# A change to a kernel

A Trainium2 kernel in Tile. Each change is traced through the code before it is run; then its result is given, and at the end why.

## The inputs

From the reference program:

~~~python
D_MODEL = 2048
BATCH = 1
SEQ = 512
DEPTH = 1
MIX_WIDTH = D_MODEL
GROUP_WIDTH = MIX_WIDTH // 2
ML_HEADS = 4
ML_HEAD_DIM = GROUP_WIDTH // ML_HEADS
RET_HEADS = 4
RET_HEAD_DIM = GROUP_WIDTH // RET_HEADS
SB_HEADS = 16
SB_HEAD_DIM = D_MODEL // SB_HEADS
CHUNK = 128
Q_BLOCK = 128
CONV_WIDTH = 4
FFN_HIDDEN = -(-8 * D_MODEL // (3 * 256)) * 256
IN0_WIDTH = 8 * GROUP_WIDTH + 2 * ML_HEADS
ROPE_BASE = 10000.0
EPS = 1e-6
kernel_name = "hybrid_mlstm_retention_stickbreaking_block"
_drawn_inputs = setup_inputs
def setup_inputs(seed: int = 0) -> dict:
    key = jax.random.key(seed)
    ks = jax.random.split(key, 24)
    f32 = jnp.float32
    dense = lambda k, fi, fo: jax.random.normal(k, (fi, fo), f32) * (fi ** -0.5)
    gain = lambda k, n: 1.0 + 0.02 * jax.random.normal(k, (n,), f32)
    b_gates0 = jnp.concatenate([
        0.1 * jax.random.normal(ks[3], (ML_HEADS,), f32),
        jnp.linspace(3.0, 6.0, ML_HEADS, dtype=f32) + 0.1 * jax.random.normal(ks[4], (ML_HEADS,), f32),
    ])
    return {
        "x": jax.random.normal(ks[0], (BATCH, SEQ, D_MODEL), f32),
        "norm_mix0": gain(ks[1], D_MODEL),
        "w_in0": dense(ks[2], D_MODEL, IN0_WIDTH),
        "b_gates0": b_gates0,
        "w_conv0": jax.random.normal(ks[5], (CONV_WIDTH, 2 * GROUP_WIDTH), f32) * (CONV_WIDTH ** -0.5),
        "g_ml0": gain(ks[6], GROUP_WIDTH),
        "g_ret0": gain(ks[7], GROUP_WIDTH),
        "w_out0": dense(ks[8], MIX_WIDTH, D_MODEL),
        "norm_ffn0": gain(ks[9], D_MODEL),
        "w_gu0": dense(ks[10], D_MODEL, 2 * FFN_HIDDEN),
        "w_down0": dense(ks[11], FFN_HIDDEN, D_MODEL),
        "norm_mix1": gain(ks[12], D_MODEL),
        "w_qkv1": dense(ks[13], D_MODEL, 3 * D_MODEL),
        "w_out1": dense(ks[14], D_MODEL, D_MODEL),
        "norm_ffn1": gain(ks[15], D_MODEL),
        "w_gu1": dense(ks[16], D_MODEL, 2 * FFN_HIDDEN),
        "w_down1": dense(ks[17], FFN_HIDDEN, D_MODEL),
        "final_norm": gain(ks[18], D_MODEL),
    }
def setup_inputs(seed=0):
    import zlib
    import numpy as np
    out = dict(_drawn_inputs(seed))
    spreads = {}
    factors = {'g_ml0': 7.412, 'g_ret0': 7.071, 'norm_ffn0': 4.227, 'final_norm': 2.843}
    for name, (base, spread) in spreads.items():
        noise = np.random.default_rng([zlib.crc32(name.encode()), seed]).standard_normal(out[name].shape)
        drawn = base * np.exp(spread * noise) if base else spread * noise
        out[name] = __import__('jax').numpy.asarray(drawn.astype(out[name].dtype))
    for name, factor in factors.items():
        out[name] = (out[name] * factor).astype(out[name].dtype)
    return out
~~~

## The kernel

This version passes the check below. Parts that the changes do not touch are left out, as marked.

~~~python
# ... lines 1 to 3 stand in the diff
import concourse.bass as bass
import concourse.tile as tile
from concourse import mybir
from concourse._compat import with_exitstack
from concourse.bass_utils import run_bass_kernel_spmd
from concourse.masks import make_identity
F32 = mybir.dt.float32
F32R = mybir.dt.float32r
AF = mybir.ActivationFunctionType
ALU = mybir.AluOpType
P = 128
D = 2048
T = 512
KT = D // P
GW = 1024
NH = 4
HD = 256
CH = 128
NC = T // CH
CONV = 4
WOFF = (0, 512, 896, 1152, 1280)
FF = 5632
FT = FF // P
EPS = 1e-6
MASKED = 1.0e30
WU = 1024
HT = T // 2
@with_exitstack
def trunk(ctx: ExitStack, tc: tile.TileContext, xT, w_in, w_gate, w_out, w_gu, w_down, w_pairs,
          vec, b_gates, w_conv, cs, mask, decay, outT):
    nc = tc.nc
    const = ctx.enter_context(tc.tile_pool(name="const", bufs=1))
    wp = ctx.enter_context(tc.tile_pool(name="wp", bufs=3))
    dram = ctx.enter_context(tc.tile_pool(name="dram", bufs=1, space=bass.MemoryType.DRAM))
    rp = ctx.enter_context(tc.tile_pool(name="rp", bufs=10, side="right"))
    accs = []
    ident = const.tile([P, P], F32, name="ident")
    make_identity(nc, ident)
    ones = const.tile([P, P], F32, name="ones")
    nc.vector.memset(ones, 1.0)
    small = const.tile([P, 2 * NC], F32, name="small")
    mhalf, bg = small[:, 0:NC], small[0:36, NC:NC + 1]
    nc.vector.memset(mhalf, -0.5)
    gv = const.tile([P, 64], F32, name="gv")
    warm = const.tile([P, NC], F32, name="warm")
    nc.scalar.copy(warm, mhalf)
    def r4(shape, dtype=F32):
        return rp.tile(shape, dtype, name="r4")
    pairs = []
    def res(m):
        return pairs[m % 8][:, m // 8, :]
    def weight(src):
# ... lines 56 to 64 stand in the diff
    def mm3(acc, wh, wl, xh, xl, first, last):
        nc.tensor.matmul(acc, wh, xh, start=first, stop=False)
        nc.tensor.matmul(acc, wh, xl, start=False, stop=False)
        nc.tensor.matmul(acc, wl, xh, start=False, stop=last)
    def halves(pool, t, bufs):
        hi = pool.tile([P, T], F32R, name="hi", bufs=bufs)
        lo = pool.tile([P, T], F32R, name="lo", bufs=bufs)
        nc.scalar.copy(hi, t)
        nc.vector.tensor_tensor(out=lo, in0=t, in1=hi.bitcast(F32), op=ALU.subtract)
        return hi, lo
    def acc_tile():
        return accs[-1].tile([P, T], F32, name="mm", bufs=3 if len(accs) == 1 else 4)
    def rms(work, psp, squares, n=NC, copy=True, aux_bufs=1):
        col = psp.tile([P, n], F32, name="aux", bufs=aux_bufs)
        for c in range(n):
            for i, sq in enumerate(squares):
                nc.tensor.matmul(col[:, c:c + 1], sq[:, c * P:(c + 1) * P], ones[:, 0:1], start=(c + i == 0),
                                 stop=(c == n - 1 and i == len(squares) - 1), skip_group_check=True)
        rs = const.tile([P, n], F32, name="rs")
        nc.vector.tensor_scalar(out=rs, in0=col, scalar1=1.0 / D, scalar2=EPS, op0=ALU.mult, op1=ALU.add)
        nc.gpsimd.tensor_tensor(out=rs, in0=rs, in1=mhalf[:, 0:n], op=ALU.pow)
        diag = work([P, n, P])
        for c in range(n):
            nc.vector.tensor_scalar_mul(diag[:, c, :], ident, rs[:, c:c + 1])
        row = psp.tile([P, n * P], F32, name="aux", bufs=aux_bufs)
        nc.tensor.matmul(row, ones, diag.rearrange("p c n -> p (c n)"), start=True, stop=True)
        if not copy:
            return row, rs
        rb = const.tile([P, n * P], F32, name="rb")
        nc.scalar.copy(rb, row)
        return rb, rs
    def repeated(row, n):
        return bass.AP(row.tensor, row.offset, [row.ap[0], [0, n], [1, T]])
    def residual_gemm(src, parts, after=None, steps=range(KT // 2)):
        for q in steps:
            wh, wl = weight(src[q])
            wh = wh.rearrange("p (n k c) -> p n k c", n=2, k=4)
            wl = wl.rearrange("p (n k c) -> p n k c", n=2, k=4)
            for n in range(2):
                acc = acc_tile()
                for k in range(4):
                    mm3(acc, wh[:, n, k, :], wl[:, n, k, :], parts[k][0], parts[k][1], k == 0, k == 3)
                r = res(q + 8 * n)
                nc.vector.tensor_add(r, r, acc)
# ... lines 109 to 115 stand in the diff
            nc.scalar.copy(out[:, :, 0, :], src)
            nc.vector.tensor_tensor(out=out[:, :, 1, :], in0=src, in1=out[:, :, 0, :].bitcast(F32), op=ALU.subtract)
        def sums(q):
            a21, a11, a22, a12 = (ts[q][:, i, :] for i in range(4))
            s = r4([P, 4, HT])
            s1, s2, s3, s4 = (s[:, i, :] for i in range(4))
            nc.vector.tensor_sub(s1, a21, a22)
            nc.vector.tensor_sub(s2, s1, a11)
            nc.vector.tensor_sub(s3, a11, a21)
            nc.vector.tensor_add(s4, a12, s2)
            two(cbs[q][:, 0:4], s)
        def combine(q, x):
            t = x.rearrange("p n (h t) -> p (n h) t", h=2) if g0 is None else r4([P, 4, HT])
            for n in range(0 if g0 is None else 2):
                g = gv[:, g0 + q + 8 * n:g0 + q + 8 * n + 1]
                half = t[:, 2 * n:2 * n + 2, :].rearrange("p h t -> p (h t)")
                if lag > 1 and n == 1:
                    nc.vector.tensor_scalar_mul(half, x[:, n, :], g)
                else:
                    nc.scalar.activation(half, x[:, n, :], AF.Copy, scale=g)
            cb = pool.tile([P, 7, 2, HT], F32R, name="cb")
            two(cb[:, first:7], t[:, first - 3:4, :])
            cbs.append(cb)
            ts.append(t)
            take(q)
            if q >= lag:
                sums(q - lag)
            if g0 is not None:
                sq = r4([P, 2, T])
                nc.scalar.activation(sq, x, AF.Square)
                if q == 0:
                    nc.gpsimd.tensor_tensor(out=total, in0=sq[:, 0, :], in1=sq[:, 1, :], op=ALU.add)
# ... lines 148 to 163 stand in the diff
                nc.tensor.matmul(acc, wh[:, ks], cbs[k][:, c, :, :], start=(first and k == 0), stop=last,
                                 skip_group_check=not first)
# ... lines 166 to 175 stand in the diff
        b21 = block(0, 1, r4([P, WU]) if j == 1 else wp.tile([P, WU], F32, name="raw"))
        b12 = block(1, 0, r4([P, WU]))
        b22 = block(1, 1, r4([P, WU]))
        a, b, c = (psp.tile([P, 2, HT], F32, name=n) for n in ("a", "b", "c"))
# ... lines 180 to 194 stand in the diff
        product(a, split(t2), S2, False)
        nc.scalar.copy(two[:, 1], a)
        t4 = added(t2, b21)
        product(c, split(q1), S1, True)
        nc.scalar.copy(two[:, 0], c)
        t3 = added(b12, b22)
        if between is not None:
            between()
        product(a, split(t3), S3, False)
        nc.vector.tensor_sub(two[:, 0], two[:, 0], a)
        product(c, split(b22), S4, False)
        nc.vector.tensor_sub(two[:, 1], c, two[:, 1])
        product(a, split(t4), A22, False)
        nc.scalar.copy(one[:, 0], a)
        yield
# ... lines 210 to 220 stand in the diff
            if j > 0:
                next(steps[j - 1], None)
            next(step)
        next(step, None)
    def by_half(row):
        return bass.AP(row.tensor, row.offset, [row.ap[0], [HT, 2], [1, HT]])
    xq = xT.rearrange("(n q p) t -> q p n t", n=2, p=P)
    pd = dram.tile([32, P, 2, T], F32, name="pd")
    rows = dram.tile([2, NH, T], F32, name="rows")
    with ExitStack() as proj:
        cbp = proj.enter_context(tc.tile_pool(name="cb0", bufs=KT // 2))
        ep = proj.enter_context(tc.tile_pool(name="ep0", bufs=4, side="right"))
        psp = proj.enter_context(tc.tile_pool(name="ps0", bufs=2, space=bass.MemoryType.PSUM))
        order = [24, 25, 26, 27, 16, 0, 4, 20, 8, 1, 5, 17, 2, 9, 6, 21, 3, 10, 18, 7, 28, 11, 22, 29, 30, 19, 31, 12, 23, 13, 14, 15]
        gacc = psp.tile([P, T], F32, name="aux")
        gw = const.tile([P, KT, 2 * NH], F32, name="gw")
        bv = []
        cols = []
        def gate_weight(s):
            raw = ep.tile([P, WU], F32, name="e4")
            nc.gpsimd.memset(raw, 0.0)
            rv = raw.rearrange("p (k c) -> p k c", c=P)
            ks = slice(s * KT // 2, (s + 1) * KT // 2)
            for i in range(2):
                nc.gpsimd.tensor_copy(rv[:, :, 32 * i:32 * i + NH], gw[:, ks, i * NH:(i + 1) * NH])
            both = ep.tile([P, KT // 2, P], F32R, name="e4")
            nc.scalar.copy(both, rv)
            nc.vector.tensor_tensor(out=both[:, :, 64:100], in0=rv[:, :, 0:36], in1=both[:, :, 0:36].bitcast(F32),
                                    op=ALU.subtract)
            bv.append(both)
        plain = order[0:2]
        pacc = [psp.tile([P, T], F32, name=n) for n in ("c", "c", "a", "b")]
        wq = []
        def products(q):
            if q == 0:
                for s in range(2):
                    gate_weight(s)
            wh, wl = (w.rearrange("p (n s c) -> p n s c", s=2, c=P) for w in wq[q])
            for s in range(2):
                xh, xl = (cbs[q][:, S4 + 2 * s:S4 + 2 * s + 2, i, :] for i in range(2))
                first, last = q + s == 0, q == KT // 2 - 1 and s == 1
                for n, acc in enumerate(pacc):
                    mm3(acc, wh[:, n, s, :], wl[:, n, s, :], xh, xl, first, last)
                for x in (xh, xl):
                    nc.tensor.matmul(gacc, bv[s][:, q, :], x, start=first and x is xh, stop=last and x is xl)
        total, cbs, combine = combinations(cbp, 0, products, 2, S4)
        nc.sync.dma_start(out=gv, in_=vec)
        for q in range(KT // 2):
            x = r4([P, 2, T])
            nc.sync.dma_start(out=x, in_=xq[q])
            raw = wp.tile([P, WU], F32, name="raw")
            nc.sync.dma_start(out=raw.rearrange("p (n c) -> p n c", c=P),
                              in_=w_in[plain[0]:plain[1] + 1, :, :, :, q * P:(q + 1) * P]
                              .rearrange("n i s p c -> p (n i s) c"))
            if q == 0:
# ... lines 276 to 295 stand in the diff
        def gates():
            space = [r4([36, 2, T]) for _ in range(3)]
# ... lines 298 to 303 stand in the diff
                                    scalar2=None, op0=ALU.add)
            nc.scalar.copy(f, fr[32:32 + NH, :])
            nc.scalar.activation(e, f, AF.Abs)
            nc.scalar.activation(e, e, AF.Exp, scale=-1.0)
            nc.vector.tensor_scalar_add(u, e, 1.0)
            nc.scalar.activation(lg, u, AF.Ln)
            nc.vector.scalar_tensor_tensor(out=d, in0=u, scalar=-1.0, in1=e, op0=ALU.add, op1=ALU.subtract)
            nc.vector.reciprocal(u, u)
            nc.vector.tensor_mul(d, d, u)
            nc.vector.tensor_sub(lg, lg, d)
            lf = e
            nc.vector.scalar_tensor_tensor(out=lf, in0=f, scalar=0.0, in1=lg, op0=ALU.min, op1=ALU.subtract)
            b, c, m = f, u, lg
            carry = const.tile([NH, NC + 1], F32, name="carry", tag="warm")
            nc.vector.memset(carry, 0.0)
            nc.gpsimd.memset(st, 0.0)
            for i in range(NC):
                s = slice(i * CH, (i + 1) * CH)
                last = slice((i + 1) * CH - 1, (i + 1) * CH)
                nc.vector.tensor_tensor_scan(out=b[:, s], data0=ones[0:NH, :], data1=lf[:, s], initial=0.0,
                                             op0=ALU.mult, op1=ALU.add)
                nc.vector.tensor_sub(c[:, s], ig[:, s], b[:, s])
                nc.vector.tensor_tensor_scan(out=m[:, s], data0=c[:, s], data1=c[:, s],
                                             initial=carry[:, i:i + 1], op0=ALU.max, op1=ALU.max)
                nc.vector.tensor_add(carry[:, i + 1:i + 2], b[:, last], m[:, last])
            nc.vector.tensor_copy(st[0:NH, :], c)
            bm = d
            nc.vector.tensor_add(bm, b, m)
            nc.scalar.activation(st[32:32 + NH, :], bm, AF.Exp, scale=-1.0)
            nc.sync.dma_start(out=rows[0], in_=m)
            nc.sync.dma_start(out=rows[1], in_=b)
            tp = psp.tile([P, T], F32, name="aux")
            for i in range(NC):
                nc.tensor.transpose(out=tp[:, i * P:i * P + 36], in_=st[:, i * CH:(i + 1) * CH],
                                    identity=ident[0:36, 0:36])
            cols.append(const.tile([P, NC, 2, NH], F32, name="cols", tag="gw"))
            tv = tp.rearrange("p (i c) -> p i c", i=NC)
            for n in range(2):
                nc.vector.tensor_copy(cols[0][:, :, n, :], tv[:, :, 32 * n:32 * n + NH])
        def stored(n):
            kind = n // 4
            def store(e, t):
                nc.sync.dma_start(out=pd[n, :, e, :].rearrange("p (h t) -> p h t", h=2), in_=t)
# ... lines 347 to 352 stand in the diff
                    nc.vector.tensor_mul(v, y, sin)
                    nc.vector.tensor_sub(u, u, v)
                    nc.vector.tensor_mul(x, x, sin)
                    nc.vector.tensor_mul(y, y, cos)
                    nc.vector.tensor_add(y, y, x)
                    x = u
                elif kind not in (2, 6):
                    for t in (x, y):
                        nc.vector.tensor_mul(t, t, norm[0])
                        if kind in (3, 7):
                            nc.scalar.activation(t, t, AF.Sigmoid if kind == 3 else AF.Silu)
# ... lines 364 to 372 stand in the diff
    yp = held.enter_context(tc.tile_pool(name="yp", bufs=4, side="right", reuse_waits="tile"))
    psh = held.enter_context(tc.tile_pool(name="psh", bufs=1, space=bass.MemoryType.PSUM, reuse_waits="tile"))
    accs.append(psh)
    with ExitStack() as mix:
        hp = mix.enter_context(tc.tile_pool(name="hp", bufs=1, reuse_waits="tile"))
        ahead = {}
        for n in (20, 16, 24):
            ahead[n] = r4([P, 2, T])
            nc.sync.dma_start(out=ahead[n], in_=pd[n])
        def load(n):
            if n in ahead:
                return ahead[n]
            t = hp.tile([P, 2, T], F32, name="ld", bufs=4)
            nc.sync.dma_start(out=t, in_=pd[n])
            return t
        def values(n):
            vt = load(n)
            v = hp.tile([P, NC, HD + 1], F32, name="v", bufs=2)
            nc.gpsimd.memset(v[:, :, HD:HD + 1], 1.0)
            for e in range(2):
                tp = psh.tile([P, T], F32, name="tp", bufs=2)
# ... lines 394 to 399 left out
        def two_parts(t, name):
            hi, lo = (hp.tile([P, 2, T], F32R, name=name + x, bufs=2) for x in "hl")
            nc.scalar.copy(hi, t)
            nc.vector.tensor_tensor(out=lo, in0=t, in1=hi.bitcast(F32), op=ALU.subtract)
            return hi, lo
# ... lines 405 to 416 left out
        def scores(qT, kT, weigh):
            w = hp.tile([P, WOFF[NC]], F32, name="w", bufs=2)
            for i in range(NC):
                ks, l0 = slice(i * CH, (i + 1) * CH), min(i, NC - 2) * CH
                sc = psh.tile([P, T], F32, name="tp", bufs=2)
                for e in range(2):
                    mm3(sc[:, l0:T], kT[0][:, e, ks], kT[1][:, e, ks], qT[0][:, e, l0:T], qT[1][:, e, l0:T],
# ... lines 424 to 426 left out
        def sums(w, v, take, width):
            for j in range(NC):
# ... lines 429 to 432 left out
                take(j, num)
        def finish(h, hn, g0, gate, pool):
            parts = []
            for e in range(2):
# ... lines 437 to 440 left out
                g = g0 + 2 * h + e
                nc.vector.scalar_tensor_tensor(out=y, in0=tp, scalar=gv[:, g:g + 1], in1=gate[:, e, :],
                                               op0=ALU.mult, op1=ALU.mult)
                parts.append(halves(pool, y, 4))
            return parts
        def mlstm_head(h, pool, out):
# ... lines 447 to 453 left out
            mb = bass.AP(mask_sb.tensor, mask_sb.offset, [mask_sb.ap[0], [0, NC], mask_sb.ap[1]])
            nc.vector.tensor_tensor(out=dm, in0=bc[:, 0, :].rearrange("p (i l) -> p i l", i=NC), in1=mb, op=ALU.add)
            def weigh(i, w, sc):
                bias = cols[:, i, 0, h:h + 1]
                for j in range(i, NC):
                    src = dm[:, i, :] if j == i else bc[:, 0, j * CH:(j + 1) * CH]
                    nc.scalar.activation(w[:, (j - i) * CH:(j - i + 1) * CH], src, AF.Exp, scale=-1.0, bias=bias)
                    if j < NC - 1:
                        nxt = hp.tile([P, 1], F32, name="bias", bufs=4)
                        nc.vector.tensor_add(nxt, bias, bc[:, 1, (j + 1) * CH - 1:(j + 1) * CH])
                        bias = nxt
                nc.vector.scalar_tensor_tensor(out=w, in0=sc, scalar=HD ** -0.5, in1=w, op0=ALU.mult, op1=ALU.mult)
            w = scores(qT, kT, weigh)
            yield
# ... lines 468 to 470 left out
            def take(i, num):
# ... lines 472 to 478 left out
            sums(w, v, take, HD + 1)
# ... lines 480 to 483 left out
            yield
            out.extend(finish(h, hn, 48, ga, pool))
        def retention_head(h, pool, out):
# ... lines 487 to 495 left out
            yield
# ... lines 497 to 499 left out
            def take(i, num):
                bs = hp.tile([P, 6], F32, name="bs", bufs=2)
                nc.vector.bn_stats(out=bs, in_=num[:, 0:HD])
                nc.scalar.copy(hn[:, i, :], num[:, 0:HD])
                nc.vector.bn_aggr(out=mv[:, i, :], in_=bs)
            sums(w, v, take, HD)
# ... lines 506 to 511 left out
            yield
            out.extend(finish(h, hn, 56, ga, pool))
        mask_sb = hp.tile([P, CH], F32, name="mask_sb", bufs=1)
        wc = hp.tile([P, CONV, KT], F32, name="wc", bufs=1)
        parts = [[] for _ in range(4)]
        heads = [retention_head(h, (hp, yp)[h // 2], parts[h // 2]) for h in range(NH)]
        heads += [mlstm_head(h, (hp, yp)[h // 2], parts[2 + h // 2]) for h in range(NH)]
        def go(h):
            if h < len(heads):
                next(heads[h], None)
        def load_residual():
            nc.sync.dma_start(out=mask_sb, in_=mask)
            nc.sync.dma_start(out=wc, in_=w_conv)
            for q in range(KT // 2):
                pairs.append(r4([P, 2, T]))
                nc.sync.dma_start(out=pairs[q], in_=xq[q])
        fill = iter([(n, q) for n in range(3) for q in range(KT // 2)])
        FILL = (0, 0, 2, 3, 3, 5, 3, 4, 4)
        go(0)
        for h in range(len(heads) + 1):
# ... lines 532 to 537 left out
            for _ in range(FILL[h]):
                n, q = next(fill)
                residual_gemm(w_out[(2, 3, 0)[n]], parts[n], steps=[q])
        fourth = parts[3]
    resd = dram.tile([KT // 2, P, 2, T], F32, name="resd")
    hd = dram.tile([FT, P, T], F32, name="hd")
    with ExitStack() as gu:
        cbp = gu.enter_context(tc.tile_pool(name="cb1", bufs=KT // 2, reuse_waits="tile"))
        def spill(q):
            nc.sync.dma_start(out=resd[q], in_=pairs[q])
        total, cbs, combine = combinations(cbp, 16, spill)
        residual_gemm(w_out[1], fourth, after=lambda q: combine(q, pairs[q]))
        held.close()
        ep = gu.enter_context(tc.tile_pool(name="ep1", bufs=4, side="right", reuse_waits="tile"))
        psf = gu.enter_context(tc.tile_pool(name="psf", bufs=2, space=bass.MemoryType.PSUM, reuse_waits="tile"))
        norm = []
        def hidden(j):
            def done(gate, up):
                gate, up = gate[:, :, 0, :], up[:, :, 0, :]
                nc.vector.tensor_mul(gate, gate, by_half(norm[0]))
                nc.scalar.activation(gate, gate, AF.Silu)
                nc.vector.tensor_mul(up, up, by_half(norm[0]))
                nc.vector.tensor_mul(up, up, gate)
                nc.sync.dma_start(out=hd[j].rearrange("p (h t) -> p h t", h=2), in_=up)
# ... lines 562 to 569 stand in the diff
                nc.sync.dma_start(out=raw, in_=hd[i:i + 2].rearrange("j p t -> p j t"))
# ... lines 571 to 660 stand in the diff
    inv = f(10000.0) ** (-np.arange(0, HD, 2, dtype=f) / f(HD))
    ang = np.arange(T, dtype=f)[:, None] * inv[None, :]
    cs = np.stack([np.cos(ang).T, np.sin(ang).T], axis=1).astype(f)
    log_g = np.log(f(1.0) - f(2.0) ** (f(-5.0) - f(2.0) * np.arange(NH, dtype=f))).astype(f)
    pos = np.arange(CH, dtype=f)
    diff = pos[None, :] - pos[:, None]
    dist = np.arange(T, dtype=f)[None, :] - pos[:, None]
    dec = np.where(dist >= 0, np.exp(np.maximum(dist, 0)[None] * log_g[:, None, None]), 0.0) * f(HD ** -0.5)
    mask = np.where(diff >= 0, 0.0, MASKED).astype(f)
    return dict(cs=cs, mask=mask, decay=dec.astype(f))
def _lay_out(i):
    c = np.ascontiguousarray
    def k_major(w):
        k, n = w.shape
        return w.reshape(k // P, P, n // P, P)
    def grouped(w):
        k, n = w.shape
# ... lines 678 to 685 stand in the diff
    tiles = c(k_major(w_in[:, :8 * GW]).reshape(2, 8, P, 64, P).transpose(3, 0, 2, 1, 4)).reshape(64, 2, P, WU)
    gu = k_major(w_gu).reshape(2, 8, P, 2, FT, P)
    vec = np.concatenate([np.asarray(i[n]).reshape(-1, P) for n in ("norm_mix0", "norm_ffn0", "final_norm", "g_ml0", "g_ret0")])
    return dict(
        xT=c(np.asarray(i["x"])[0].T),
        w_in=tiles.reshape(32, 2, 2, P, WU),
        w_gate=c(w_in[:, 8 * GW:].reshape(KT, P, 2 * NH).transpose(1, 0, 2)),
# ... lines 693 to 699 stand in the diff
    )
def kernel(**inputs):
    arrays = {**_lay_out(inputs), **_tables()}
    nc = bacc.Bacc("TRN2", target_bir_lowering=False, num_devices=1)
    args = {n: nc.dram_tensor(f"in_{n}", a.shape, mybir.dt.from_np(a.dtype), kind="ExternalInput").ap()
            for n, a in arrays.items()}
    outT = nc.dram_tensor("outT", (D, T), F32, kind="ExternalOutput").ap()
    with tile.TileContext(nc) as tc:
        trunk(tc, outT=outT, **args)
    r = run_bass_kernel_spmd(nc, [{f"in_{n}": a for n, a in arrays.items()}], core_ids=[0])
    return np.ascontiguousarray(r.results[0]["outT"].T)[None]
~~~

## The check

Each version is built for the chip and then run in the instruction-level simulator with its race detector on. The run must end, and the outputs must be finite and agree with the reference within bounds. A version can fail by a data race, a semaphore race, a deadlock, NaN or inf, wrong values, a read of memory that it has not written, or a refusal by the build. The simulator fills memory that was never written with NaN and refuses most reads of bytes that still belong to an earlier tile. Tile gives a tile its slot at its first write; tiles of one tag take their slots in the order in which the code first writes them, while other ready work may be reordered; a deadlock over slots is found when the kernel is built.

## Change 1, to the kernel above

~~~diff
--- before.py
+++ after.py
@@ -1,3 +1,4 @@
+import itertools
 from contextlib import ExitStack
 import numpy as np
 import concourse.bacc as bacc
@@ -56,9 +57,11 @@
         raw = wp.tile([P, WU], F32, name="raw")
         nc.sync.dma_start(out=raw, in_=src)
         return split(raw)
+    more = itertools.repeat(None)
     def split(raw, hi=None, lo=None):
         if hi is None:
-            hi, lo = wp.tile([P, WU], F32R, name="whi"), wp.tile([P, WU], F32R, name="wlo")
+            hi, lo = next(more) or (wp.tile([P, WU], F32R, name=n) for n in ("whi", "wlo"))
+            hi, lo = hi[:, 0:raw.shape[1]], lo[:, 0:raw.shape[1]]
         nc.scalar.copy(hi, raw)
         nc.vector.tensor_tensor(out=lo, in0=raw, in1=hi.bitcast(F32), op=ALU.subtract)
         return hi, lo
@@ -109,7 +112,7 @@
             if after is not None:
                 after(q)
     S1, S2, S3, S4, A11, A22, A12 = range(7)
-    def combinations(pool, g0, take, lag=1, first=A11):
+    def combinations(pool, g0, take, lag=1, first=A11, n_pairs=KT // 2):
         total = None if g0 is None else const.tile([P, T], F32, name="total", tag="rb")
         cbs, ts = [], []
         def two(out, src):
@@ -148,16 +151,17 @@
                 else:
                     for n in range(2):
                         nc.gpsimd.tensor_tensor(out=total, in0=total, in1=sq[:, n, :], op=ALU.add)
-            if q == KT // 2 - 1:
+            if q == n_pairs - 1:
                 for late in range(q + 1 - lag, q + 1):
                     sums(late)
         return total, cbs, combine
-    def strassen(j, src, cbs, ep, psp, done, between=None, ahead=None):
-        def product(acc, w, c, first, ks=range(KT // 2)):
+    def strassen(j, src, cbs, ep, psp, done, between=None):
+        n_k = len(cbs)
+        def product(acc, w, c, first, ks=range(n_k)):
             wh, wl = w
             for k in ks:
                 ks = slice(k * P, (k + 1) * P)
-                last = k == KT // 2 - 1
+                last = k == n_k - 1
                 small = (acc[:, 0, :], wl[:, ks], cbs[k][:, c, 0, :])
                 if last:
                     nc.tensor.matmul(*small, start=False, stop=False, skip_group_check=not first)
@@ -166,10 +170,11 @@
                 if not last:
                     nc.tensor.matmul(*small, start=False, stop=False, skip_group_check=not first)
         def block(i, s, raw):
+            raw = raw[:, 0:n_k * P]
             nc.sync.dma_start(out=raw, in_=src[i, s])
             return raw
         def added(x, y):
-            t = r4([P, WU])
+            t = r4([P, WU])[:, 0:n_k * P]
             nc.vector.tensor_add(t, x, y)
             return t
         b11 = block(0, 0, wp.tile([P, WU], F32, name="raw"))
@@ -180,15 +185,13 @@
         one = ep.tile([P, 2, 2, HT], F32, name="e4")
         two = ep.tile([P, 2, 2, HT], F32, name="e4")
         wa, wb = split(b11), split(b21)
-        last = KT // 2 - 1 if j == 0 else KT // 2
+        last = n_k - 1 if j == 0 else n_k
         product(a, wa, A11, True, range(last))
         product(b, wb, A12, True, range(last))
-        product(a, wa, A11, True, range(last, KT // 2))
+        product(a, wa, A11, True, range(last, n_k))
         nc.scalar.copy(one[:, 1], a)
-        product(b, wb, A12, True, range(last, KT // 2))
+        product(b, wb, A12, True, range(last, n_k))
         yield
-        if ahead is not None:
-            ahead()
         nc.vector.tensor_add(one[:, 1], one[:, 1], b)
         q1 = added(b11, b12)
         t2 = added(q1, b22)
@@ -210,11 +213,13 @@
         for x in (two, one):
             nc.vector.tensor_add(x[:, :, 0, :], x[:, :, 0, :], x[:, :, 1, :])
         done(one, two)
-    def all_pairs(pairs_of_tiles, cbs, ep, psp, between):
-        steps = [strassen(j, src, cbs, ep, psp, done, between.get(j), *ahead)
-                 for j, (src, done, *ahead) in enumerate(pairs_of_tiles)]
+    def all_pairs(pairs_of_tiles, cbs, ep, psp, between, primed=None):
+        steps = [strassen(j, src, cbs, ep, psp, done, between.get(j))
+                 for j, (src, done) in enumerate(pairs_of_tiles)]
         for step in steps[:2]:
             next(step)
+        if primed is not None:
+            primed()
         for j, step in enumerate(steps):
             if j > 1:
                 next(step)
@@ -276,20 +281,11 @@
                 nc.sync.dma_start(out=gw, in_=w_gate)
             wq.append(split(raw))
             combine(q, x)
-        plain_out = [[ep.tile([P, 2, 2, HT], F32, name="e4") for _ in range(2)] for _ in plain]
-        for n, acc in enumerate(pacc):
-            nc.scalar.copy(plain_out[n // 2][n % 2][:, :, 0, :], acc.rearrange("p (h t) -> p h t", h=2))
-        gsum = r4([P, T])[0:36]
-        nc.scalar.copy(gsum, gacc[64:100])
-        nc.vector.tensor_add(gsum, gsum, gacc[0:36])
-        cst = r4([P, 2, T])
-        nc.sync.dma_start(out=cst, in_=cs)
-        nc.sync.dma_start(out=bg[0:NH, :], in_=b_gates[0:NH, :])
-        nc.sync.dma_start(out=bg[32:32 + NH, :], in_=b_gates[NH:2 * NH, :])
-        norm = []
+        norm, gate_rows = [], []
         def normalise():
             rb, rs = rms(r4, psp, [total], aux_bufs=2)
             norm.extend((by_half(rb), rs))
+            gsum, cst = gate_rows
             for e in range(2):
                 nc.vector.tensor_mul(cst[:, e, :], cst[:, e, :], rb)
             nc.vector.tensor_mul(gsum, gsum, rb[0:36, :])
@@ -298,6 +294,7 @@
             st = space[0][:, 0, :]
             e, u, lg, d, f = (x[0:NH, n, :] for x, n in ((space[0], 1), (space[1], 0), (space[1], 1),
                                                          (space[2], 0), (space[2], 1)))
+            gsum = gate_rows[0]
             fr, ig = gsum, gsum[0:NH, :]
             nc.vector.tensor_scalar(out=ig, in0=ig, scalar1=bg[0:NH, :], scalar2=None, op0=ALU.add)
             nc.vector.tensor_scalar(out=fr[32:32 + NH, :], in0=fr[32:32 + NH, :], scalar1=bg[32:32 + NH, :],
@@ -347,6 +344,7 @@
             def done(one, two):
                 x, y = one[:, :, 0, :], two[:, :, 0, :]
                 if kind in (4, 5):
+                    cst = gate_rows[1]
                     cos, sin = by_half(cst[:, 0, :]), by_half(cst[:, 1, :])
                     u, v = one[:, :, 1, :], two[:, :, 1, :]
                     nc.vector.tensor_mul(u, x, cos)
@@ -364,9 +362,21 @@
                 store(0, x)
                 store(1, y)
             return done
-        for n, out in zip(plain, plain_out):
-            stored(n)(*out)
-        all_pairs([(w_in[n], stored(n)) for n in order[2:]], cbs, ep, psp, {0: normalise})
+        def plain_done():
+            plain_out = [[ep.tile([P, 2, 2, HT], F32, name="e4") for _ in range(2)] for _ in plain]
+            for n, acc in enumerate(pacc):
+                nc.scalar.copy(plain_out[n // 2][n % 2][:, :, 0, :], acc.rearrange("p (h t) -> p h t", h=2))
+            gsum = r4([P, T])[0:36]
+            nc.scalar.copy(gsum, gacc[64:100])
+            nc.vector.tensor_add(gsum, gsum, gacc[0:36])
+            cst = r4([P, 2, T])
+            nc.sync.dma_start(out=cst, in_=cs)
+            nc.sync.dma_start(out=bg[0:NH, :], in_=b_gates[0:NH, :])
+            nc.sync.dma_start(out=bg[32:32 + NH, :], in_=b_gates[NH:2 * NH, :])
+            for n, out in zip(plain, plain_out):
+                stored(n)(*out)
+            gate_rows.extend((gsum, cst))
+        all_pairs([(w_in[n], stored(n)) for n in order[2:]], cbs, ep, psp, {0: normalise}, plain_done)
         gates()
     rs, cols = norm[1], cols[0]
     held = ExitStack()
@@ -562,8 +572,8 @@
             return done
         all_pairs([(w_gu[j], hidden(j)) for j in range(FT)], cbs, ep, psf,
                   {0: lambda: norm.extend(rms(r4, psf, [total]))})
-        yd = [dram.tile([KT // 2, P, 2, T], F32, name="yd%d" % i) for i in range(4)]
-        def plainly(g, out):
+        sums = [dram.tile([KT // 2, P, 2, T], F32, name="sum%d" % i) for i in range(4)]
+        def parts_of(g):
             parts = []
             for i in range(4 * g, 4 * g + 4, 2):
                 raw, hi, lo = r4([P, 2, T]), r4([P, 2, T], F32R), r4([P, 2, T], F32R)
@@ -571,90 +581,119 @@
                 nc.scalar.copy(hi, raw)
                 nc.vector.tensor_tensor(out=lo, in0=raw, in1=hi.bitcast(F32), op=ALU.subtract)
                 parts += [(hi[:, e, :], lo[:, e, :]) for e in range(2)]
-            _, cbs, combine = combinations(cbp, None, lambda q: None)
+            return parts
+        def plainly(g, src, out):
+            parts = parts_of(g)
+            _, cbs, combine = combinations(cbp, None, lambda q: None, n_pairs=6)
             for q in range(KT // 2):
-                x = ep.tile([P, 2, T], F32, name="e4")
-                nc.sync.dma_start(out=x, in_=hd[4 * g + 4 + q:4 * g + 13 + q:8].rearrange("j p t -> p j t"))
+                if q < 6:
+                    x = ep.tile([P, 2, T], F32, name="e4")
+                    nc.sync.dma_start(out=x, in_=hd[4 * g + 4 + q:4 * g + 11 + q:6].rearrange("j p t -> p j t"))
+                r = r4([P, 2, T])
+                nc.sync.dma_start(out=r, in_=src[q])
                 wh, wl = (w.rearrange("p (n k c) -> p n k c", n=2, k=4) for w in weight(w_down[g][q]))
-                y = r4([P, 2, T])
                 for n in range(2):
                     acc = psf.tile([P, T], F32, name="abc"[(2 * q + n) % 3])
                     for k in range(4):
                         mm3(acc, wh[:, n, k, :], wl[:, n, k, :], parts[k][0], parts[k][1], k == 0, k == 3)
-                    nc.scalar.copy(y[:, n, :], acc)
-                nc.sync.dma_start(out=out[q], in_=y)
-                combine(q, x)
+                    nc.vector.tensor_add(r[:, n, :], r[:, n, :], acc)
+                nc.sync.dma_start(out=out[q], in_=r)
+                if q < 6:
+                    combine(q, x)
             return cbs
-        def added_up(q, a, b, out):
-            r = []
-            def ahead():
-                for src in (a, b):
-                    r.append(r4([P, 2, T]))
-                    nc.sync.dma_start(out=r[-1], in_=src[q])
+        def kept_sum(out):
             def done(one, two):
-                for x in r:
-                    for n, t in enumerate((one[:, :, 0, :], two[:, :, 0, :])):
-                        nc.vector.tensor_add(t, t, x[:, n, :].rearrange("p (h t) -> p h t", h=2))
                 for n, t in enumerate((one[:, :, 0, :], two[:, :, 0, :])):
-                    nc.sync.dma_start(out=out[q][:, n, :].rearrange("p (h t) -> p h t", h=2), in_=t)
-            return done, ahead
-        for i, (a, b) in enumerate(((resd, yd[0]), (yd[1], yd[2]))):
-            cbs = plainly(5 * i, yd[2 * i])
-            all_pairs([(w_pairs[i, q], *added_up(q, a, b, yd[2 * i + 1])) for q in range(KT // 2)], cbs, ep, psf, {})
+                    nc.sync.dma_start(out=out[:, n, :].rearrange("p (h t) -> p h t", h=2), in_=t)
+            return done
+        for i, src in enumerate((resd, sums[0])):
+            cbs = plainly(4 * i, src, sums[2 * i])
+            his, los = (cbp.tile([P, 3, WU], F32R, name="cb") for _ in range(2))
+            more = itertools.cycle([w for n in range(3) for w in (None, (his[:, n], los[:, n]))])
+            all_pairs([(w_pairs[i, q], kept_sum(sums[2 * i + 1][q])) for q in range(KT // 2)], cbs, ep, psf, {})
+            more = itertools.repeat(None)
+        parts = parts_of(8)
     with ExitStack() as down:
         dp = down.enter_context(tc.tile_pool(name="dp", bufs=2, reuse_waits="tile"))
         ep = down.enter_context(tc.tile_pool(name="ep2", bufs=4, side="right", reuse_waits="tile"))
         psd = down.enter_context(tc.tile_pool(name="psd", bufs=1, space=bass.MemoryType.PSUM, reuse_waits="tile"))
-        raw = dp.tile([P, 4, T], F32, name="hr", bufs=1)
-        parts = dp.tile([P, 4, 2, 2, HT], F32R, name="hs", bufs=1)
-        nc.sync.dma_start(out=raw, in_=hd[FT - 4:FT].rearrange("j p t -> p j t"))
-        src, hi, lo = raw.rearrange("p j (x t) -> p j x t", x=2), parts[:, :, :, 0, :], parts[:, :, :, 1, :]
-        nc.scalar.copy(hi, src)
-        nc.vector.tensor_tensor(out=lo, in0=src, in1=hi.bitcast(F32), op=ALU.subtract)
+        accs.append(psd)
+        for q in range(KT // 2):
+            pairs[q] = dp.tile([P, 2, T], F32, name="res", bufs=8)
+            nc.sync.dma_start(out=pairs[q], in_=sums[2][q])
+        def group(g):
+            raw = dp.tile([P, 4, T], F32, name="hr", bufs=1)
+            both = dp.tile([P, 4, 2, T], F32R, name="hs")
+            nc.sync.dma_start(out=raw, in_=hd[4 * g:4 * g + 4].rearrange("j p t -> p j t"))
+            if g < FT // 4 - 1:
+                src, hi, lo = raw, both[:, :, 0, :], both[:, :, 1, :]
+            else:
+                both = both.rearrange("p j x (h t) -> p j x h t", h=2)
+                src, hi, lo = raw.rearrange("p j (x t) -> p j x t", x=2), both[:, :, :, 0, :], both[:, :, :, 1, :]
+            nc.scalar.copy(hi, src)
+            nc.vector.tensor_tensor(out=lo, in0=src, in1=hi.bitcast(F32), op=ALU.subtract)
+            return [(hi[:, e], lo[:, e]) for e in range(4)] if g < FT // 4 - 1 else both
         kept = []
-        for q in range(KT // 2):
+        def keep(q):
             raw = wp.tile([P, WU], F32, name="raw")
             nc.sync.dma_start(out=raw, in_=w_down[FT // 4 - 1][q])
-            pairs[q] = dp.tile([P, 2, T], F32, name="res", bufs=8)
-            nc.sync.dma_start(out=pairs[q], in_=yd[3][q])
             if q < 5:
                 hi, lo = r4([P, WU], F32R), r4([P, WU], F32R)
             else:
                 hi, lo = (dp.tile([P, WU], F32R, name="kept", bufs=6) for _ in range(2))
             kept.append(split(raw, hi, lo))
+        def add_sum(i, q):
+            x = ep.tile([P, 2, T], F32, name="e4")
+            nc.sync.dma_start(out=x, in_=sums[i][q])
+            nc.vector.tensor_add(pairs[q], pairs[q], x)
+        def last_sum(q):
+            keep(q)
+            add_sum(3, q)
+        nxt = group(9)
+        residual_gemm(w_down[8], parts, lambda q: add_sum(1, q))
+        parts, nxt = nxt, group(10)
+        residual_gemm(w_down[9], parts, last_sum)
+        parts = nxt
         ov = outT.rearrange("(n q p) t -> q p n t", n=2, p=P)
         for hf in range(2):
             ts = slice(hf * HT, (hf + 1) * HT)
-            total = ep.tile([P, 2, HT], F32, name="e4")
+            squares = []
             def after(q):
                 r = pairs[q][:, :, ts]
-                sq = total if q == 0 else ep.tile([P, 2, HT], F32, name="e4")
+                sq = ep.tile([P, 2, HT], F32, name="e4")
                 nc.scalar.activation(sq, r, AF.Square)
                 for n in range(2):
                     m = q + 8 * n
                     nc.scalar.activation(res(m)[:, ts], res(m)[:, ts], AF.Copy, scale=gv[:, 32 + m:33 + m])
-                if q > 0:
-                    nc.vector.tensor_add(total, total, sq)
+                if 0 < q < KT // 2 - 1:
+                    nc.vector.tensor_add(squares[0], squares[0], sq)
+                else:
+                    squares.append(sq)
             for q in range(KT // 2):
                 wh, wl = (w.rearrange("p (n k c) -> p n k c", n=2, k=4) for w in kept[q])
                 for n in range(2):
                     acc = psd.tile([P, 2, HT], F32, name="mm", bufs=4)
+                    r = res(q + 8 * n)[:, ts]
                     for k in range(4):
-                        small = (acc[:, 0, :], wl[:, n, k, :], parts[:, k, hf, 0, :])
+                        x = parts[:, k, hf]
+                        if hf == 1:
+                            mm3(acc[:, 0, :], wh[:, n, k, :], wl[:, n, k, :], x[:, 0], x[:, 1], k == 0, k == 3)
+                            continue
+                        small = (acc[:, 0, :], wl[:, n, k, :], x[:, 0])
                         if k == 3:
                             nc.tensor.matmul(*small, start=False, stop=False)
-                        nc.tensor.matmul(acc, wh[:, n, k, :], parts[:, k, hf], start=(k == 0), stop=(k == 3))
+                        nc.tensor.matmul(acc, wh[:, n, k, :], x, start=(k == 0), stop=(k == 3))
                         if k < 3:
                             nc.tensor.matmul(*small, start=False, stop=False)
-                    r = res(q + 8 * n)[:, ts]
-                    for i in range(2):
+                    for i in range(2 - hf):
                         nc.vector.tensor_add(r, r, acc[:, i, :])
                 after(q)
-            row, _ = rms(lambda shape: ep.tile(shape, F32, name="e4"), psd, [total[:, n, :] for n in range(2)], 2, False)
+            row, _ = rms(lambda shape: ep.tile(shape, F32, name="e4"), psd,
+                         [sq[:, n, :] for sq in squares for n in range(2)], 2, False)
+            row = bass.AP(row.tensor, row.offset, [row.ap[0], [0, 2], row.ap[1]])
             for q in range(KT // 2):
-                o = dp.tile([P, 2, HT], F32, name="o", bufs=4)
-                for n in range(2):
-                    nc.vector.tensor_mul(o[:, n, :], pairs[q][:, n, ts], row)
+                o = dp.tile([P, 2, HT], F32, name="o", bufs=8)
+                nc.vector.tensor_mul(o, pairs[q][:, :, ts], row)
                 nc.sync.dma_start(out=ov[q][:, :, ts], in_=o)
 def _tables():
     f = np.float32
@@ -678,8 +717,8 @@
         v = w.reshape(k // 512, 4, P, 2, n // 256, P)
         return c(v.transpose(0, 4, 2, 3, 1, 5)).reshape(k // 512, n // 256, P, WU)
     def paired(w):
-        v = w.reshape(2, 8, P, 2, 8, P)
-        return c(v.transpose(4, 3, 0, 2, 1, 5)).reshape(8, 2, 2, P, WU)
+        v = w.reshape(2, 6, P, 2, 8, P)
+        return c(v.transpose(4, 3, 0, 2, 1, 5)).reshape(8, 2, 2, P, 6 * P)
     w_in = np.asarray(i["w_in0"])
     w_gu = np.asarray(i["w_gu0"])
     w_down = np.asarray(i["w_down0"])
@@ -693,7 +732,7 @@
         w_out=grouped(np.asarray(i["w_out0"])),
         w_gu=c(gu.transpose(4, 3, 0, 2, 1, 5)).reshape(FT, 2, 2, P, WU),
         w_down=grouped(w_down),
-        w_pairs=np.stack([paired(w_down[k * P:(k + 16) * P]) for k in (4, 24)]),
+        w_pairs=np.stack([paired(w_down[k * P:(k + 12) * P]) for k in (4, 20)]),
         vec=c(vec.T),
         b_gates=c(np.asarray(i["b_gates0"]).reshape(2 * NH, 1)),
         w_conv=c(np.asarray(i["w_conv0"]).reshape(CONV, KT, P).transpose(2, 0, 1)),
~~~

### Trace

1. The hunks in order.
   - Import of `itertools`. `split` draws its destination from `more` and slices it to the width of `raw`.
   - `combinations` gains `n_pairs`. `strassen` takes `n_k = len(cbs)`, loses `ahead`, and narrows `block` and `added`.
   - `all_pairs` gains `primed`, called after the first stages of steps 0 and 1.
   - In the projection, the `plain_out` copies, `gsum`, `cst` and the gate bias loads move from before `all_pairs` into `plain_done`, passed as `primed`. This touches tag `e4` of `ep0` and tags `a`, `b`, `c`, `aux` of `ps0`.
   - Down projection: `sums` replaces `yd`; `plainly` reads a running sum and uses six pairs; the Strassen steps after it use spare `cb` tiles as weight halves.
   - Tail: groups 8 and 9 go through `residual_gemm`, group 10 by halves, and the squares list changes.
   - Host: `paired` uses 6 blocks, and `w_pairs` starts at 4 and 20.

2. `split`. Does the name `more` resolve and does the unpacking work? `more = itertools.repeat(None)` is bound in `trunk` before any call, and the later `more = itertools.cycle(...)` is in the same function scope, so the closure sees it. `next(more) or (... for n in ("whi", "wlo"))` unpacks a two-item generator when None comes out. For the plain phase `raw.shape[1]` is 1024, so the slice is the whole tile.

3. Strassen with `n_k`. In the projection, `cbs` is returned by `combinations` and has 8 entries when `all_pairs` runs; generators read `len(cbs)` at their first `next`, after filling. With six pairs, the last `k` is 5, and `raw[:, 0:768]` matches `w_pairs` rows of `6 * P`. Closed.

4. `plain_done` and names. `gate_rows` is filled by `plain_done` before step 0 resumes, and `normalise` runs as `between` in step 0's second stage, so `gsum, cst = gate_rows` has two items. `gates()` and kinds 4 and 5 read it later still. No name is read before it is bound.

5. PSUM slots around the moved copies. `ps0` has `bufs=2`. The four accumulators are `pacc = [... for n in ("c", "c", "a", "b")]`, so tag `c` has both slots taken, tag `a` one, and tag `b` one. They are first written in `products(0)`. Step 0 then takes `a, b, c` tiles: its first stage writes `a` (call it a0) in the second `a` slot and `b` (b0) in the second `b` slot. Its `c` is not written in the first stage. Step 1's first stage does `product(a, wa, A11, True, ...)` on the third `a` tile, a1. Which slot can a1 have? Only that of `pacc[2]`, once its reader has run, or that of a0, once step 0 has finished with it.

6. When does a0 let go? Step 0's second stage writes it again: `product(a, split(t2), S2, False)`, then S3, then A22, the last read being `nc.scalar.copy(one[:, 0], a)`. Between them stand `nc.scalar.copy(two[:, 1], a)` and the writes into `two[:, 0]`. So a0 is released only after the first write of step 0's `two`.

7. When does `pacc[2]` let go? Its only reader is now in `plain_done`: `nc.scalar.copy(plain_out[n // 2][n % 2][:, :, 0, :], ...)` with n = 2, which is the first write of `plain_out[1][0]`, a tile of tag `e4` in `ep0`.

8. Order of first writes in tag `e4` (4 slots). The code writes: raw and `both` of gate weight 0, raw and `both` of gate weight 1; then, in step 0's first stage, `nc.scalar.copy(one[:, 1], a)` writes one0; in step 1's first stage the same line writes one1; then `plain_done` writes p0, p1, p2, p3; then step 0's second stage writes two0. The `e4` tile that `pacc[2]` must be copied into, p2, stands behind one1.

9. Could the scheduler still lift the p2 copy ahead of step 1's first stage? Other ready work may be reordered, but tiles of one tag are first written in code order. So p2 may not take a slot before one1 has. one1's first write is the copy out of a1, which needs the A11 product into a1, which needs an `a` slot. By step 5 that slot comes from `pacc[2]`, by step 7 after p2, or from a0, by step 6 after two0, and two0 stands behind p0 to p3 and thus behind one1 too. Each route leads back to one1:
   - one1 needs a1;
   - a1 needs `pacc[2]` or a0 released;
   - `pacc[2]` needs p2 written, a0 needs two0 written;
   - p2 and two0 come after one1 in tag `e4`.

   Nothing outside this ring frees a slot of tag `a`: `bufs=2` is fixed, and the tag's tiles so far are `pacc[2]`, a0 and a1. The same ring holds for tag `b`: its third tile, b1, needs `pacc[3]`, copied into p3.

10. Does the earlier order escape it? There the four copies ran before `all_pairs`, so p0 to p3 stood before one0 and one1 in `e4`, and `pacc[2]` was drained with no dependence on step 1. Orders 24 and 25 are kind 6, so `stored` skips the norm work and the stores need only the copies. The removed placement was thus what freed the `a` slot in time, and the new placement lacks it. Tiles of tag `e4` are first written in code order, so p2 and two0 stay behind one1 and the number of free `e4` slots does not matter.

11. Remaining places, briefly. `hd[4 * g + 4 + q:4 * g + 11 + q:6]` picks two rows, for g = 0 and q = 0 rows 4 and 10, for g = 4 and q = 5 rows 25 and 31, matching `w_pairs` at 4 and 20 with two halves of six blocks. Blocks 0 to 31 are covered by the two rounds, 32 to 35 by `parts_of(8)`, 36 to 39 and 40 to 43 by `group(9)` and `group(10)`: all 44.

12. The spare `cb` tiles: six `cb` tiles plus `his` and `los` make 8, the pool's count; `[P, 3, WU]` is 12288 bytes against 14336 for `[P, 7, 2, HT]`. The cycle has six entries against seven splits a step, so halves are reused across steps, but reuse inside a live tile is an ordinary tracked write after read.

13. The tail. `sums[3]` is written in round 1 by `kept_sum` from Strassen alone, `sums[2]` carries the running total from `sums[0]`, and `add_sum(1, q)` and `add_sum(3, q)` add the others; the sum is complete. In the tail, `squares` ends with two tiles, the folded one and that of q = 7. With `hf == 1`, `mm3` writes only `acc[:, 0, :]` and only that half is added. These close.

14. Weighing. The ring in step 9 uses only printed lines, and it holds on every schedule that keeps first writes of a tag in order. It occurs in the first projection, before anything later can matter, and is a deadlock over slots that the build should report. The arithmetic and the later buffers give no earlier fault. The forecast is a deadlock.

Verdict before the run: it deadlocks (chance of passing: 5 in 100).

### Result

The version deadlocked.

~~~text
DeadlockException: Deadlock detected!
Tile a_597 (needed by I-610, InstMatmult from kernel.py::168) is waiting for a slot of tag 'a' (without tag= or offset=, a tile's tag is its name) of pool 'ps0' (bufs=2); all of that tag's slots are held by a_543, a_93.
Tile c_545 (needed by I-694, InstMatmult from kernel.py::168) is waiting for a slot of tag 'c' (without tag= or offset=, a tile's tag is its name) of pool 'ps0' (bufs=2); all of that tag's slots are held by c_91, c_92.
Tile whi_754 (needed by I-756, InstTensorCopy from kernel.py::65) is waiting for a slot of tag 'whi' (without tag= or offset=, a tile's tag is its name) of pool 'wp' (bufs=3); all of that tag's slots are held by whi_602, whi_690, whi_733.
Tile raw_1088 (needed by I-1089, InstDMACopy from kernel.py::174) is waiting for a slot of tag 'raw' (without tag= or offset=, a tile's tag is its name) of pool 'wp' (bufs=3); all of that tag's slots are held by raw_1086, raw_914, raw_916.
Tile r4_920 (needed by I-921, InstDMACopy from kernel.py::174) is waiting for a slot of tag 'r4' (without tag= or offset=, a tile's tag is its name) of pool 'rp' (bufs=10); all of that tag's slots are held by r4_541, r4_595, r4_651, r4_654, r4_688, r4_801, r4_803, r4_826, r4_849, r4_918.
If the tiles on a line above must be live at the same time, raise bufs= for their tag or give some of them another tag.
  line 746, in kernel: with tile.TileContext(nc) as tc:
~~~

## Trying a fix

Step 9 found this ring: a_597 is step 1's tile, a_93 is `pacc[2]` and a_543 is step 0's. A repair must drain `pacc[2]` and `pacc[3]` before step 1's first stage; calling `primed` between both first stages keeps the copies behind step 0's products.

~~~diff
--- before.py
+++ after.py
@@ -217,8 +217,8 @@
         steps = [strassen(j, src, cbs, ep, psp, done, between.get(j))
                  for j, (src, done) in enumerate(pairs_of_tiles)]
-        for step in steps[:2]:
-            next(step)
+        next(steps[0])
         if primed is not None:
             primed()
+        next(steps[1])
         for j, step in enumerate(steps):
             if j > 1:
~~~

Step 0 fits beside `pacc` in tags `a` and `b`. In `e4` the order becomes one0, p0 to p3, one1; the gate tiles leave slots for the first four, and the stores of p0 and p1 free those for p3 and one1. Tag `r4` keeps its earlier peak. The risk is a later fault that the deadlock hid. A pass is likely. Chance of passing: 84 in 100.

The patched version passed the check.

The run confirms that draining the accumulators between the two first stages removes the deadlock, and the check finds no second fault; the patched version was not run on a chip. The patch cures the fault and gives up issuing step 1's first stage ahead of the copies. "A repair must drain `pacc[2]` and `pacc[3]`" is too strong: step 0's `b` is freed by `nc.vector.tensor_add(one[:, 1], one[:, 1], b)`, without the copy of `pacc[3]`.

## Why change 1 failed

Tiles of one tag are first written in code order, so a tile whose first write waits for another tag's slot holds back every later tile of its own tag. The rule comes from the stated check. Before the change the four `plain_out` copies stood ahead of `all_pairs`, so no `one` came before them in `e4` and their accumulators could always drain.

On a chip. The build stops while the instructions are being ordered, so no program exists and nothing reaches a chip.

The trace in hindsight. Steps 5 to 9 decided it, and their ring for tag `a` holds.

Step 9 is false in "The same ring holds for tag `b`". Step 0's `b` is last read by `nc.vector.tensor_add(one[:, 1], one[:, 1], b)`, which writes step 0's `one`, already first written, and needs no later `e4` tile. Its slot can therefore come free without `pacc[3]`; the message lists no wait on `b`.

The trace did not name step 0's `c` as waiting too, behind the copies of the two `pacc` tiles of tag `c`. The patched version passed, so neither the six-pair rounds nor the new tail held a second fault that the check finds.

To carry over. When copies that free the slots of one tag are moved later in the code, list the first writes of their destination tag in code order. Check that none standing earlier waits for a slot that only those copies, or work behind a later first write of that destination tag, can free.
